# A change to a kernel

A Trainium2 kernel in Tile. Each change is traced through the code before it is run; then its result is given, and at the end why.

## The inputs

From the reference program:

~~~python
D_MODEL = 1024
BATCH = 1
SEQ = 2048
DEPTH = 1
ATTN_HEADS = 8
ATTN_KV_HEADS = 2
ATTN_HEAD_DIM = 64
WINDOW = 128
DN_HEADS = 4
DN_KEY_DIM = 128
DN_VALUE_DIM = 128
CONV_WIDTH = 4
CHUNK = 64
D_FF = 4 * D_MODEL
LN_EPS = 1e-5
RMS_EPS = 1e-6
DEEPNORM_ALPHA = (2 * DEPTH) ** 0.25
DEEPNORM_BETA = (8 * DEPTH) ** -0.25
ATTN_Q_W = ATTN_HEADS * ATTN_HEAD_DIM
ATTN_KV_W = ATTN_KV_HEADS * ATTN_HEAD_DIM
DN_QK_W = DN_HEADS * DN_KEY_DIM
DN_V_W = DN_HEADS * DN_VALUE_DIM
DN_CONV_W = 2 * DN_QK_W + DN_V_W
GATE_W = 2 * D_MODEL
SPLIT_POINTS = (
    ATTN_Q_W,
    ATTN_Q_W + ATTN_KV_W,
    ATTN_Q_W + 2 * ATTN_KV_W,
    ATTN_Q_W + 2 * ATTN_KV_W + DN_CONV_W,
    ATTN_Q_W + 2 * ATTN_KV_W + DN_CONV_W + DN_V_W,
    ATTN_Q_W + 2 * ATTN_KV_W + DN_CONV_W + DN_V_W + DN_HEADS,
    ATTN_Q_W + 2 * ATTN_KV_W + DN_CONV_W + DN_V_W + 2 * DN_HEADS,
)
IN_WIDTH = ATTN_Q_W + 2 * ATTN_KV_W + DN_CONV_W + DN_V_W + 2 * DN_HEADS + GATE_W
_drawn_inputs = setup_inputs
def setup_inputs(seed: int = 0) -> dict:
    key = jax.random.key(seed)
    ks = jax.random.split(key, 16)
    f32 = jnp.float32
    x = jax.random.normal(ks[0], (BATCH, SEQ, D_MODEL), f32)
    w_in = jax.random.normal(ks[1], (DEPTH, D_MODEL, IN_WIDTH), f32) * D_MODEL ** -0.5
    conv_w = jax.random.normal(ks[2], (DEPTH, CONV_WIDTH, DN_CONV_W), f32) * CONV_WIDTH ** -0.5
    attn_sinks = jax.random.normal(ks[3], (DEPTH, ATTN_HEADS), f32) * 0.5
    dn_a_log = jnp.log(jax.random.uniform(ks[4], (DEPTH, DN_HEADS), f32, 1.0, 16.0))
    dt = jnp.exp(jax.random.uniform(ks[5], (DEPTH, DN_HEADS), f32, float(np.log(1e-3)), float(np.log(1e-1))))
    dn_dt_bias = dt + jnp.log(-jnp.expm1(-dt))
    dn_norm_w = 1.0 + 0.02 * jax.random.normal(ks[6], (DEPTH, DN_VALUE_DIM), f32)
    w_attn_out = jax.random.normal(ks[7], (DEPTH, ATTN_Q_W, D_MODEL), f32) * ATTN_Q_W ** -0.5
    w_dn_out = jax.random.normal(ks[8], (DEPTH, DN_V_W, D_MODEL), f32) * DN_V_W ** -0.5
    w_out = jax.random.normal(ks[9], (DEPTH, D_MODEL, D_MODEL), f32) * (D_MODEL ** -0.5 * DEEPNORM_BETA)
    ln1_g = 1.0 + 0.02 * jax.random.normal(ks[10], (DEPTH, D_MODEL), f32)
    ln1_b = 0.02 * jax.random.normal(ks[11], (DEPTH, D_MODEL), f32)
    w_up = jax.random.normal(ks[12], (DEPTH, D_MODEL, D_FF), f32) * D_MODEL ** -0.5
    w_down = jax.random.normal(ks[13], (DEPTH, D_FF, D_MODEL), f32) * (D_FF ** -0.5 * DEEPNORM_BETA)
    ln2_g = 1.0 + 0.02 * jax.random.normal(ks[14], (DEPTH, D_MODEL), f32)
    ln2_b = 0.02 * jax.random.normal(ks[15], (DEPTH, D_MODEL), f32)
    return {"x": x, "w_in": w_in, "conv_w": conv_w, "attn_sinks": attn_sinks,
            "dn_a_log": dn_a_log, "dn_dt_bias": dn_dt_bias, "dn_norm_w": dn_norm_w,
            "w_attn_out": w_attn_out, "w_dn_out": w_dn_out, "w_out": w_out,
            "ln1_g": ln1_g, "ln1_b": ln1_b, "w_up": w_up, "w_down": w_down,
            "ln2_g": ln2_g, "ln2_b": ln2_b}
def setup_inputs(seed=0):
    import zlib
    import numpy as np
    out = dict(_drawn_inputs(seed))
    spreads = {}
    factors = {'attn_sinks': 200.0,
     'dn_a_log': 3.529,
     'dn_norm_w': 26.677,
     'ln1_g': 2.793,
     'ln1_b': 2.695,
     'ln2_g': 23.622,
     'ln2_b': 23.582,
     'w_attn_out': 5.894}
    for name, (base, spread) in spreads.items():
        noise = np.random.default_rng([zlib.crc32(name.encode()), seed]).standard_normal(out[name].shape)
        drawn = base * np.exp(spread * noise) if base else spread * noise
        out[name] = __import__('jax').numpy.asarray(drawn.astype(out[name].dtype))
    for name, factor in factors.items():
        out[name] = (out[name] * factor).astype(out[name].dtype)
    return out
~~~

## The kernel

This version passes the check below. Parts that the changes do not touch are left out, as marked.

~~~python
from contextlib import ExitStack, nullcontext
import concourse.bass as bass
import concourse.tile as tile
from concourse import mybir
from concourse._compat import with_exitstack
from concourse.masks import make_identity
F32 = mybir.dt.float32
F32R = mybir.dt.float32r
AF = mybir.ActivationFunctionType
ALU = mybir.AluOpType
PSUM = bass.MemoryType.PSUM
DRAM = bass.MemoryType.DRAM
P = 128
T = 2048
D = 1024
NK = D // P
TQ = 512
NQ = T // TQ
DFF = 4096
ALPHA = 2.0 ** 0.25
LN_EPS = 1e-5
EPS = 1e-6
NEG = -1e30
COL_AQ, COL_AK, COL_AV = 0, 512, 640
COL_DN, COL_DZ, COL_DB = 768, 2304, 2816
COL_GA, COL_GB = 2824, 3848
def bc(ap, n):
    return ap.unsqueeze(2).to_broadcast([ap.shape[0], ap.shape[1], n])
def bc_mid(ap, n):
    return ap.unsqueeze(1).to_broadcast([ap.shape[0], n, ap.shape[1]])
def flat(ap):
    return ap.rearrange("p a b -> p (a b)")
@with_exitstack
def hybrid_layer(ctx: ExitStack, tc: tile.TileContext, x, w_in, conv_w, sinks, a_log, dt_bias, norm_w,
                 w_attn, w_dn, w_out, ln1_g, ln1_b, w_up, w_down, ln2_g, ln2_b, out):
    nc = tc.nc
    V, A, G, PE = nc.vector, nc.scalar, nc.gpsimd, nc.tensor
    x = x[0]
    out = out[0]
    w_in, w_attn, w_dn, w_out, w_up, w_down = (w[0] for w in (w_in, w_attn, w_dn, w_out, w_up, w_down))
    uid = [0]
    def new(pool, shape, tag, bufs, dt=F32):
        uid[0] += 1
        name = f"{tag}_{uid[0]}"
        n = 1
        for s_ in shape[1:]:
            n *= s_
        if n < 64 and pool in tiny:
            pool = tiny[pool]
        if pool in offchip or n % 32 == 0:
            return pool.tile(shape, dt, tag=tag, name=name, bufs=bufs)
        t = pool.tile([shape[0], -(-n // 32) * 32], dt, tag=tag, name=name, bufs=bufs)[:, 0:n]
        if len(shape) == 2:
            return t
        names = "abc"[0:len(shape) - 1]
        return t.rearrange(f"p ({' '.join(names)}) -> p {' '.join(names)}", **dict(zip(names, shape[1:])))
    offchip = []
    tiny = {}
    dram = ctx.enter_context(tc.tile_pool(name="dram", bufs=1, space=DRAM))
    offchip.append(dram)
    ya_d = [new(dram, [P, 4, TQ], f"ya{q}", 1) for q in range(NQ)]
    yb_d = [new(dram, [P, 4, TQ], f"yb{q}", 1) for q in range(NQ)]
    tg_d = [new(dram, [P, 2 * NK, TQ], f"tg{q}", 1) for q in range(NQ)]
    x1_d = [new(dram, [P, D], f"x1{t}", 1) for t in range(T // P)]
    def pool(stack, name, **kw):
        p_ = stack.enter_context(tc.tile_pool(name=name, bufs=1, reuse_waits="tile", **kw))
        if kw:
            offchip.append(p_)
        return p_
    wpool = pool(ctx, "wpool")
    xpool = pool(ctx, "xpool")
    const = pool(ctx, "const")
    pj = pool(ctx, "pj", space=PSUM)
    WB = 2
    NG = 5
    H_EVAC, H_CONV, H_GRAM, H_BI = 6, 36, 12, 300
    H_INV, H_R, H_VN, H_ST = 11, 8, 8, 8
    H_S, H_T, H_O, H_A0, H_X = 24, 20, 10, 100, 3
    HP = 600
    BI = V
    ST = nc.gpsimd
    BO = nc.sync
    LO = V
    ident = new(const, [P, P], "ident", 1)
    make_identity(nc, ident)
    ctx.enter_context(tc.manual_schedule(engines={mybir.EngineType.PE}))
    def split(raw, hi, lo, lo_eng=None):
        A.activation(hi, raw, AF.Copy)
        (lo_eng or V).tensor_tensor(lo, raw, hi, ALU.subtract)
    wpools = [wpool]
    turn = [0]
    def raw_tile(shape):
        return new(wpools[turn[0] % len(wpools)], [P] + shape, "w", 3 * WB)
    def weights(src, shape, lo_eng=None, load=None):
        raw = raw_tile(shape)
        wp = wpools[turn[0] % len(wpools)]
        turn[0] += 1
        hi = new(wp, [P] + shape, "w", 3 * WB, F32R)
        lo = new(wp, [P] + shape, "w", 3 * WB, F32R)
        with tc.high_priority(offset=HP):
            if load is None:
                nc.sync.dma_start(raw, src)
            else:
                load(raw)
            split(raw, hi, lo, lo_eng)
        return hi, lo
    def acc_bank(shape=(P, TQ)):
        return new(pj, list(shape), "pj", 2)
    def rows(t0):
        return x[t0:t0 + P, :]
    def product(pp, wh, wl, xh, xl, nk, k0=0):
        n = 0
        for k in range(nk):
            for a, b in ((wh, xh), (wh, xl), (wl, xh)):
                PE.matmul(pp, lhsT=a[:, k0 + k, :], rhs=b[k // 4][:, k % 4, :], start=n == 0, stop=n == 3 * nk - 1)
                n += 1
    with ExitStack() as st:
        sb = pool(st, "a_sb")
        late = pool(st, "a_late")
        tiny[sb] = tiny[late] = pool(st, "a_tiny")
        offchip.append(tiny[sb])
        ps = pool(st, "a_ps", space=PSUM)
# ... lines 123 to 126 left out
        def start(gen, wait=0):
            streams.append([gen, wait])
        def tick():
            for s_ in list(streams):
# ... lines 131 to 141 left out
        def drive(*fills):
            for fill in fills:
                for n in fill:
                    for _ in range(n):
                        tick()
        def drain():
            n = 0
            while streams:
                tick()
                n += 1
                assert n < 100000
        def transpose_x(q, kh, dst):
            xh_ = new(xpool, [P, 4, TQ], "xh", 2, F32R)
            xl_ = new(xpool, [P, 4, TQ], "xl", 2, F32R)
            dst[0].append(xh_)
            dst[1].append(xl_)
            for tp in range(2):
                t = raw_tile([2, 4, P])
                turn[0] += 1
                r0 = q * TQ + tp * 256
                with tc.high_priority(offset=HP):
                    nc.sync.dma_start(t.rearrange("p b k c -> p b (k c)"), x[r0:r0 + 256, kh * 512:kh * 512 + 512].rearrange("(b p) c -> p b c", p=P))
                for b in range(2):
                    tb = 2 * tp + b
                    sl = slice(tb * P, (tb + 1) * P)
                    ps_ = new(ps, [P, 4, P], "d", 4)
                    for k in range(4):
                        PE.transpose(ps_[:, k, :], t[:, b, k, :], ident)
                    A.activation(xh_[:, :, sl], ps_, AF.Copy)
                    V.tensor_tensor(xl_[:, :, sl], ps_, xh_[:, :, sl], ALU.subtract)
                    yield H_X
        def only(*gens):
            for gen in gens:
                for n in gen:
                    yield n
# ... lines 177 to 179 left out
        def load_db():
            nc.sync.dma_start(wdb_raw, w_in[:, COL_DB:COL_DB + 8].rearrange("(k p) c -> p k c", p=P))
            split(wdb_raw, wdb[:, :, 0:8], wdb[:, :, 8:16])
        def decay_half(dbp, xt_, kh):
            for k in range(4 * kh, 4 * kh + 4):
                for n in range(2):
# ... lines 186 to 238 left out
        junk = new(sb, [P, P], "junk", 1)
        for q in range(NQ):
            xh, xl = xn
            done = {}
            def count(key):
                done[key] = done.get(key, 0) + 1
            def reached(key, n):
                return lambda: done.get(key, 0) >= n
            def proj(col, evac, lo_eng=G):
                if q == 0:
                    wh, wl = weights(w_in[:, col:col + P].rearrange("(k p) c -> p k c", p=P), [NK, P], lo_eng)
# ... lines 250 to 267 left out
            def small(tag, bufs=1):
                return new(sb, [P, 4, 4], tag, bufs)
            def bank(shape=(P, 4, P)):
                return new(ps, list(shape), "d", 4)
            def t2(dt=F32):
                return new(sb, [P, 4, P], "t2", 6, dt)
            beta, g, gl, neg = small("beta"), small("g"), small("gl"), small("neg")
# ... lines 275 to 277 left out
            def decay_proj():
                yield from decay_half(dbp0, (xh, xl), 1)
                start(decay(dbp0), 6)
                yield 1
# ... lines 282 to 327 left out
            vsc, bb, eqc = small("vsc"), small("bb"), small("eqc")
            def conv(gi, dst, pp):
                cin = new(sb, [P, 3 + TQ], "cin", 2)
                A.activation(cin[:, 3:], pp, AF.Copy)
# ... lines 332 to 340 left out
                V.scalar_tensor_tensor(dst, r(th), 1.0, r(acc), ALU.add, ALU.mult)
            def token_major(src):
                tp = bank()
                for c in range(4):
# ... lines 345 to 358 left out
                def evac(pp):
                    conv((4, 0)[which] + h, dst, pp)
                    start(later(), H_CONV)
# ... lines 362 to 369 left out
                def evac(pp):
                    vf = new(sb, [P, 4, P], "vf", 1)
                    conv(8 + h, vf, pp)
                    start(later(vf), H_CONV)
# ... lines 374 to 376 left out
            def gram():
# ... lines 378 to 382 left out
                V.tensor_scalar(eqc, ssq, EPS * P, 4 * EPS * EPS * P, ALU.mult, ALU.add)
                def halves(c, hp):
                    src = kq[:, 2 * hp:2 * hp + 2, c, :]
                    hi, lo = (t2(F32R).rearrange("p (h w) t -> p h (w t)", h=2) for _ in range(2))
# ... lines 387 to 569 left out
                def evac(pp):
                    tg = new(late, [P, TQ], "tg", 2)
                    A.activation(tg, pp, AF.Tanh, scale=0.5)
                    ST.dma_start(tg_d[q][:, m, :], tg)
# ... lines 574 to 673 left out
            def matrices():
                yield reached("decay", 1)
                yield from decay_matrices()
# ... lines 677 to 714 left out
            drain()
    wpool2 = pool(ctx, "wpool2")
    xpool2 = pool(ctx, "xpool2")
    wpools[:] = [wpool, wpool2]
    def transpose_x1(s, dst, bank):
        for half in range(2):
            p_ = (xpool2, xpool)[half]
            xh = [new(p_, [P, 4, TQ], "xh", 2, F32R) for _ in range(2)]
            xl = [new(p_, [P, 4, TQ], "xl", 2, F32R) for _ in range(2)]
            dst.append((xh, xl))
            for tb in range(4):
                t = raw_tile([D])
                turn[0] += 1
                with tc.high_priority(offset=HP):
                    nc.sync.dma_start(t, x1_d[s * 8 + half * 4 + tb])
                sl = slice(tb * P, (tb + 1) * P)
                for kh in range(2):
                    ps_ = bank((P, 4, P))
                    for k in range(4):
                        PE.transpose(ps_[:, k, :], t[:, (kh * 4 + k) * P:(kh * 4 + k + 1) * P], ident)
                    A.activation(xh[kh][:, :, sl], ps_, AF.Copy)
                    V.tensor_tensor(xl[kh][:, :, sl], ps_, xh[kh][:, :, sl], ALU.subtract)
                    yield
    def layer_norm(pool, r, gt, bt_, mh, dst, stats=None, halves=False, lend=False):
        if stats is None:
            stats = new(pool, [P, 2, 6], "bn", 2)
            for i in range(2):
                V.bn_stats(stats[:, i, :], r[:, i * 512:(i + 1) * 512])
        mv = new(pool, [P, 2], "mv", 2)
        V.bn_aggr(mv, stats.rearrange("p a b -> p (a b)"))
        rs = new(pool, [P, 1], "rs", 2)
        V.tensor_scalar(rs, mv[:, 1:2], LN_EPS, None, ALU.add)
        G.tensor_tensor(rs, rs, mh, ALU.pow)
        if lend:
            V.scalar_tensor_tensor(r, r, mv[:, 0:1], gt, ALU.subtract, ALU.mult)
            A.activation(r, r, AF.Copy, scale=rs)
            G.tensor_tensor(r, r, bt_, ALU.add)
            return ST.dma_start(dst, r)
        parts = [slice(0, 512), slice(512, 1024)] if halves else [slice(0, D)]
        for c in parts:
            V.scalar_tensor_tensor(r[:, c], r[:, c], mv[:, 0:1], gt[:, c], ALU.subtract, ALU.mult)
        for c in parts:
            V.scalar_tensor_tensor(r[:, c], r[:, c], rs, bt_[:, c], ALU.mult, ALU.add)
            (nc.sync if halves else ST).dma_start(dst[:, c], r[:, c])
    with ExitStack() as st:
        sb = pool(st, "b_sb")
        tiny[sb] = pool(st, "b_tiny")
        offchip.append(tiny[sb])
        ps = pool(st, "b_ps", space=PSUM)
        def prepare(q):
            xp = (xpool2, xpool)[q % 2]
            ys = []
            for src in (ya_d[q], yb_d[q]):
                yh = new(xp, [P, 4, TQ], "xh", 2, F32R)
                yl = new(xp, [P, 4, TQ], "xl", 2, F32R)
                for hf in range(2):
                    yr = new(sb, [P, 2, TQ], "yr", 4)
                    if q == 0:
                        with tc.high_priority(offset=HP):
                            loads.append(nc.sync.dma_start(yr, src[:, 2 * hf:2 * hf + 2, :]))
                    else:
                        G.dma_start(yr, src[:, 2 * hf:2 * hf + 2, :])
                    split(yr, yh[:, 2 * hf:2 * hf + 2, :], yl[:, 2 * hf:2 * hf + 2, :])
                ys.append((yh, yl))
            return ys
        norms = []
        loads = []
        ready = prepare(0)
        gt = new(sb, [P, D], "lng", 1)
        G.dma_start(gt, ln1_g[0].partition_broadcast(P))
        bt_ = new(sb, [P, D], "lnb", 1)
        G.dma_start(bt_, ln1_b[0].partition_broadcast(P))
        mh = new(sb, [P, 1], "mh", 1)
        V.memset(mh, -0.5)
        for q in range(NQ):
            t0 = q * TQ
            ys = ready
            mgh = new(sb, [P, NK, TQ], "mgh", 1, F32R)
            mgl = new(sb, [P, NK, TQ], "mgl", 1, F32R)
            for m in range(NK):
                gates = []
                for i in range(2):
                    th = new(sb, [P, TQ], "tg", 6)
                    G.dma_start(th, tg_d[q][:, i * NK + m, :])
                    gates.append(th)
                if m > 0 and norms:
                    r, dst = norms.pop(0)
                    layer_norm(sb, r, gt, bt_, mh, dst)
                if m == 3 and q + 1 < NQ:
                    ready = prepare(q + 1)
                ms = slice(m * P, (m + 1) * P)
                def load_y(raw):
                    wa = w_attn.rearrange("(j t d) c -> j d t c", j=2, t=4)
                    for j in range(2):
                        nc.sync.dma_start(raw[64 * j:64 * j + 64, 0:4, :], wa[j][:, :, ms])
                    nc.sync.dma_start(raw[:, 4:8, :], w_dn[:, ms].rearrange("(k p) c -> p k c", p=P))
                with (tc.issue_after(loads[-1].ins) if q == 0 and m >= 2 else nullcontext()):
                    wh, wl = weights(None, [NK, P], load=load_y)
                mixed = []
                for i in range(2):
# ... lines 815 to 819 left out
                A.activation(mgh[:, m, :], gates[0], AF.Copy, scale=0.5)
                V.scalar_tensor_tensor(mgl[:, m, :], gates[0], 0.5, mgh[:, m, :], ALU.mult, ALU.subtract)
            xt = []
            steps = transpose_x1(0, xt, acc_bank) if q == NQ - 1 else iter(())
            rt = []
            for tb in range(4):
                r = new(sb, [P, D], "r", 4)
                G.dma_start(r, rows(t0 + tb * P))
                rt.append(r)
            for ch in range(2):
                cs = slice(ch * 512, ch * 512 + 512)
                accs = [new(ps, [P, 512], "b", 6) for _ in range(4)]
                for kk in range(4):
                    src = w_out[kk * 256:kk * 256 + 256, cs].rearrange("(k p) c -> p k c", p=P)
                    wh, wl = weights(src, [2, 512])
                    for tb in range(4):
                        if tb % 2 == 0:
                            next(steps, None)
                        ts_ = slice(tb * P, tb * P + P)
                        for k in range(2):
                            kg = 2 * kk + k
# ... lines 841 to 844 left out
            for tb in range(4):
                norms.append((rt[tb], x1_d[q * 4 + tb]))
        while norms:
            r, dst = norms.pop(0)
            layer_norm(sb, r, gt, bt_, mh, dst)
    with ExitStack() as st:
        sb = pool(st, "c_sb")
        tiny[sb] = pool(st, "c_tiny")
        offchip.append(tiny[sb])
        ps = pool(st, "c_ps", space=PSUM)
        gt = new(sb, [P, D], "lng", 1)
        G.dma_start(gt, ln2_g[0].partition_broadcast(P))
        bt_ = new(sb, [P, D], "lnb", 1)
        G.dma_start(bt_, ln2_b[0].partition_broadcast(P))
        mh = new(sb, [P, 1], "mh", 1)
        V.memset(mh, -0.5)
        TS = 1024
        HC = 512
        for s in range(T // TS):
            acc = []
            for tb in range(8):
                r = new(sb, [P, D], "r", 8)
                with (tc.issue_after(store.ins) if s else nullcontext()):
                    G.dma_start(r, x1_d[s * 8 + tb])
                acc.append(r)
            last = s == T // TS - 1
            for hc in range(DFF // HC):
                hh, hl, relus = {}, {}, []
                for m in range(HC // P):
                    c0 = hc * HC + m * P
                    back = 4
                    with (tc.issue_after(relus[-back].ins) if len(relus) >= back else nullcontext()):
                        wh, wl = weights(w_up[:, c0:c0 + P].rearrange("(k p) c -> p k c", p=P), [NK, P])
                    for half in range(2):
                        pp = acc_bank()
                        product(pp, wh, wl, *xt[half], NK)
                        rl = new(sb, [P, 512], "rl", 2)
                        h_ = new(sb, [P, 512], "hh", 10, F32R)
                        l_ = new(sb, [P, 512], "hl", 10, F32R)
                        with tc.high_priority(offset=200):
                            relus.append(A.activation(rl, pp, AF.Relu))
                            A.activation(h_, rl, AF.Square)
                            V.tensor_tensor(rl, rl, rl, ALU.mult)
                            V.tensor_tensor(l_, rl, h_, ALU.subtract)
                        hh[m, half], hl[m, half] = h_, l_
                xt_next = []
                steps = transpose_x1(s + 1, xt_next, lambda sh: new(ps, list(sh), "dn", 6)) if hc == DFF // HC - 1 and not last else iter(())
                def down(ch, tb, wd):
                    cs = slice(ch * 512, ch * 512 + 512)
                    half, sl = tb // 4, slice((tb % 4) * P, (tb % 4 + 1) * P)
                    pp = new(ps, [P, 512], "dn", 6)
                    n = 0
                    for k in range(4):
                        wh, wl = wd[k // 2]
                        for a, b in ((hh, wh), (hh, wl), (hl, wh)):
                            PE.matmul(pp, lhsT=a[k, half][:, sl], rhs=b[:, k % 2, :], start=n == 0, stop=n == 11)
                            n += 1
                    V.scalar_tensor_tensor(acc[tb][:, cs], acc[tb][:, cs], ALPHA if hc == 0 else 1.0, pp, ALU.mult, ALU.add)
                def down_weights(ch):
                    cs = slice(ch * 512, ch * 512 + 512)
                    r0 = hc * HC
                    return [weights(w_down[r0 + kk * 256:r0 + kk * 256 + 256, cs].rearrange("(k p) c -> p k c", p=P), [2, 512])
                            for kk in range(2)]
                if hc < DFF // HC - 1:
                    for ch in range(2):
                        wd = down_weights(ch)
                        for tb in range(8):
                            down(ch, tb, wd)
                else:
                    wd = [down_weights(0), down_weights(1)]
                    for tb in range(8):
                        stats = new(sb, [P, 2, 6], "bn", 2)
                        for ch in range(2):
                            next(steps, None)
                            down(ch, tb, wd[ch])
                            V.bn_stats(stats[:, ch, :], acc[tb][:, ch * 512:ch * 512 + 512])
                        t0 = s * TS + tb * P
                        store = layer_norm(sb, acc[tb], gt, bt_, mh, out[t0:t0 + P, :], stats, last and tb == 7, not last)
                    xt = xt_next
_INS = ["x", "w_in", "conv_w", "attn_sinks", "dn_a_log", "dn_dt_bias", "dn_norm_w", "w_attn_out", "w_dn_out", "w_out",
        "ln1_g", "ln1_b", "w_up", "w_down", "ln2_g", "ln2_b"]
_OUTS = [((1, 2048, 1024), "float32")]
def kernel(**inputs):
# ... lines 928 to 934 left out
    for name in _INS:
        a = _np.ascontiguousarray(inputs[name])
        arrays[f"in_{name}_dram"] = a
        args.append(nc.dram_tensor(f"in_{name}_dram", a.shape, _mybir.dt.from_np(a.dtype), kind="ExternalInput").ap())
    for i, (shape, dtype) in enumerate(_OUTS):
        dt = _mybir.dt.from_np(_np.dtype(dtype))
        args.append(nc.dram_tensor(f"out_{i}_dram", shape, dt, kind="ExternalOutput").ap())
# ... lines 942 to 947 left out
~~~

## The check

Each version is built for the chip and then run in the instruction-level simulator with its race detector on. The run must end, and the outputs must be finite and agree with the reference within bounds. A version can fail by a data race, a semaphore race, a deadlock, NaN or inf, wrong values, a read of memory that it has not written, or a refusal by the build. The simulator fills memory that was never written with NaN and refuses most reads of bytes that still belong to an earlier tile. Tile gives a tile its slot at its first write; tiles of one tag take their slots in the order in which the code first writes them, while other ready work may be reordered; a deadlock over slots is found when the kernel is built. The race detector takes semaphore waits and drains, with what follows from them, as order. Queue order serves between TensorE's matmuls and transposes, except in the row-tile case below; on another engine it does not order a compute instruction's write after an earlier compute instruction's read, whatever the distance. It also counts as data races, when nothing orders them, two engines on one PSUM bank and 32-partition quadrant, reads included; two matmuls from different row tiles of one tiling mode into one bank and quadrant; and two Pool instructions in which different Q7 cores both read or both write the same 16 partitions, the cores being counted from each operand's start partition. A wait on an engine's compute instruction covers its earlier compute instructions. Most reads of SBUF or PSUM bytes last written under another tensor's name are refused, padding included.

## Change 1, to the kernel above

~~~diff
--- before.py
+++ after.py
@@ -151,8 +151,8 @@
                 n += 1
                 assert n < 100000
         def transpose_x(q, kh, dst):
-            xh_ = new(xpool, [P, 4, TQ], "xh", 2, F32R)
-            xl_ = new(xpool, [P, 4, TQ], "xl", 2, F32R)
+            xp = new(xpool, [P, 2, 4, TQ], f"x{2 + kh}", 1, F32R)
+            xh_, xl_ = xp[:, 0], xp[:, 1]
             dst[0].append(xh_)
             dst[1].append(xl_)
             for tp in range(2):
@@ -715,93 +715,138 @@
             drain()
     wpool2 = pool(ctx, "wpool2")
     xpool2 = pool(ctx, "xpool2")
+    xpool3 = pool(ctx, "xpool3")
+    rpool = pool(ctx, "rpool")
+    lnpool = pool(ctx, "lnpool")
+    lnt = pool(ctx, "lnt")
+    offchip.append(lnt)
     wpools[:] = [wpool, wpool2]
-    def transpose_x1(s, dst, bank):
-        for half in range(2):
-            p_ = (xpool2, xpool)[half]
-            xh = [new(p_, [P, 4, TQ], "xh", 2, F32R) for _ in range(2)]
-            xl = [new(p_, [P, 4, TQ], "xl", 2, F32R) for _ in range(2)]
-            dst.append((xh, xl))
-            for tb in range(4):
-                t = raw_tile([D])
-                turn[0] += 1
-                with tc.high_priority(offset=HP):
-                    nc.sync.dma_start(t, x1_d[s * 8 + half * 4 + tb])
-                sl = slice(tb * P, (tb + 1) * P)
-                for kh in range(2):
-                    ps_ = bank((P, 4, P))
-                    for k in range(4):
-                        PE.transpose(ps_[:, k, :], t[:, (kh * 4 + k) * P:(kh * 4 + k + 1) * P], ident)
-                    A.activation(xh[kh][:, :, sl], ps_, AF.Copy)
-                    V.tensor_tensor(xl[kh][:, :, sl], ps_, xh[kh][:, :, sl], ALU.subtract)
-                    yield
-    def layer_norm(pool, r, gt, bt_, mh, dst, stats=None, halves=False, lend=False):
+    x1t_d = [new(dram, [P, 2, 2, 4, TQ], f"x1t{s}", 1) for s in range(2)]
+    xsum_d = [new(dram, [P, 4, 4 * TQ], f"xsum{s}", 1) for s in range(2)]
+    def slot(dt=F32R):
+        t = new(wpools[turn[0] % 2], [P, 2, TQ], "w", 3 * WB, dt)
+        turn[0] += 1
+        return t
+    def xslot(i, shape=(2, 4, TQ), dt=F32R):
+        p_ = (xpool2, xpool2, xpool, xpool, xpool3, xpool3, xpool3)[i]
+        return new(p_, [P] + list(shape), f"x{i}", 1, dt)
+    def row_tile():
+        return new(rpool, [P, D], "r", 4)
+    def layer_norm(r, gt, bt_, mh, dst, stats=None, halves=False):
         if stats is None:
-            stats = new(pool, [P, 2, 6], "bn", 2)
+            stats = new(lnt, [P, 2, 6], "bn", 2)
             for i in range(2):
                 V.bn_stats(stats[:, i, :], r[:, i * 512:(i + 1) * 512])
-        mv = new(pool, [P, 2], "mv", 2)
+        mv = new(lnt, [P, 2], "mv", 2)
         V.bn_aggr(mv, stats.rearrange("p a b -> p (a b)"))
-        rs = new(pool, [P, 1], "rs", 2)
+        rs = new(lnt, [P, 1], "rs", 2)
         V.tensor_scalar(rs, mv[:, 1:2], LN_EPS, None, ALU.add)
         G.tensor_tensor(rs, rs, mh, ALU.pow)
-        if lend:
-            V.scalar_tensor_tensor(r, r, mv[:, 0:1], gt, ALU.subtract, ALU.mult)
-            A.activation(r, r, AF.Copy, scale=rs)
-            G.tensor_tensor(r, r, bt_, ALU.add)
-            return ST.dma_start(dst, r)
         parts = [slice(0, 512), slice(512, 1024)] if halves else [slice(0, D)]
         for c in parts:
             V.scalar_tensor_tensor(r[:, c], r[:, c], mv[:, 0:1], gt[:, c], ALU.subtract, ALU.mult)
         for c in parts:
             V.scalar_tensor_tensor(r[:, c], r[:, c], rs, bt_[:, c], ALU.mult, ALU.add)
             (nc.sync if halves else ST).dma_start(dst[:, c], r[:, c])
+    def block_sums(t, b11, b12, b21, b22, eng):
+        eng.tensor_tensor(t[:, 0], b12, b11, ALU.subtract)
+        eng.tensor_tensor(t[:, 1], b22, b12, ALU.subtract)
+        eng.tensor_tensor(t[:, 3], b22, t[:, 0], ALU.subtract)
+        eng.tensor_tensor(t[:, 2], b21, t[:, 3], ALU.subtract)
+    def x_sums(s, tile_, n):
+        for c in range(4 * TQ // n):
+            cs = slice(c * n, c * n + n)
+            t = tile_(c)
+            nc.sync.dma_start(t, x1t_d[s].rearrange("p a b k t -> p (a b) (k t)")[:, :, cs])
+            yield
+            block_sums(t, t[:, 0], t[:, 1], t[:, 2], t[:, 3], G)
+            ST.dma_start(xsum_d[s][:, :, cs], t)
+            yield
+    SEVEN = (("A11", "B11", "X"), ("S1", "T1", "Z"), ("S2", "T2", "X"), ("A12", "B21", "Y"),
+             ("S3", "T3", "X"), ("S4", "B22", "Z"), ("A22", "T4", "X"))
+    LEFT = [a for a, _, _ in SEVEN]
+    RIGHT = [b for _, b, _ in SEVEN]
+    HOME = {"B11": 0, "T1": 1, "T2": 2, "T3": 3, "B21": 4, "B22": 5, "T4": 6}
+    SUMS = {"T1": 0, "T3": 1, "T4": 2, "T2": 3}
+    def x_operand(s, name, dst, raws, lo_eng=None):
+        t = xslot(HOME[name])
+        if name in SUMS:
+            src = xsum_d[s][:, SUMS[name], :]
+        else:
+            src = x1t_d[s][:, int(name[1]) - 1, int(name[2]) - 1].rearrange("p k t -> p (k t)")
+        hi, lo = (t[:, i].rearrange("p k t -> p (k t)") for i in range(2))
+        for i, raw in enumerate(raws):
+            cs = slice(i * D, i * D + D)
+            nc.sync.dma_start(raw, src[:, cs])
+            split(raw, hi[:, cs], lo[:, cs], lo_eng)
+        dst[name] = (hi, lo)
+    xops = [{}, {}]
+    norms = []
+    gt = new(lnpool, [P, D], "lng", 1)
+    bt_ = new(lnpool, [P, D], "lnb", 1)
+    mh = new(lnt, [P, 1], "mh", 1)
     with ExitStack() as st:
         sb = pool(st, "b_sb")
-        tiny[sb] = pool(st, "b_tiny")
-        offchip.append(tiny[sb])
         ps = pool(st, "b_ps", space=PSUM)
         def prepare(q):
-            xp = (xpool2, xpool)[q % 2]
             ys = []
-            for src in (ya_d[q], yb_d[q]):
-                yh = new(xp, [P, 4, TQ], "xh", 2, F32R)
-                yl = new(xp, [P, 4, TQ], "xl", 2, F32R)
+            for i, src in enumerate((ya_d[q], yb_d[q])):
+                t = xslot(2 * (q % 2) + i)
+                yh, yl = t[:, 0], t[:, 1]
                 for hf in range(2):
-                    yr = new(sb, [P, 2, TQ], "yr", 4)
+                    hs = slice(2 * hf, 2 * hf + 2)
+                    raw = stage[:, 2 * i + hf]
                     if q == 0:
                         with tc.high_priority(offset=HP):
-                            loads.append(nc.sync.dma_start(yr, src[:, 2 * hf:2 * hf + 2, :]))
+                            loads.append(nc.sync.dma_start(raw, src[:, hs, :]))
                     else:
-                        G.dma_start(yr, src[:, 2 * hf:2 * hf + 2, :])
-                    split(yr, yh[:, 2 * hf:2 * hf + 2, :], yl[:, 2 * hf:2 * hf + 2, :])
+                        G.dma_start(raw, src[:, hs, :])
+                    split(raw, yh[:, hs, :], yl[:, hs, :])
                 ys.append((yh, yl))
             return ys
-        norms = []
+        stage = xslot(5, (4, 2, TQ), F32)
+        turned = []
         loads = []
         ready = prepare(0)
-        gt = new(sb, [P, D], "lng", 1)
         G.dma_start(gt, ln1_g[0].partition_broadcast(P))
-        bt_ = new(sb, [P, D], "lnb", 1)
         G.dma_start(bt_, ln1_b[0].partition_broadcast(P))
-        mh = new(sb, [P, 1], "mh", 1)
         V.memset(mh, -0.5)
+        tgs = xslot(4, (8, TQ), F32)
+        tgn = 0
+        def turn_rows(r, t):
+            s, th, tb = t // 8, t // 4 % 2, t % 4
+            for kh in range(2):
+                ps_ = acc_bank((P, 4, P))
+                for k in range(4):
+                    PE.transpose(ps_[:, k, :], r[:, (kh * 4 + k) * P:(kh * 4 + k + 1) * P], ident)
+                xt = new(sb, [P, 4, P], "xt", 2)
+                A.activation(xt, ps_, AF.Copy)
+                G.dma_start(x1t_d[s][:, kh, th, :, tb * P:tb * P + P], xt)
         for q in range(NQ):
             t0 = q * TQ
             ys = ready
-            mgh = new(sb, [P, NK, TQ], "mgh", 1, F32R)
+            lastq = q == NQ - 1
+            mgh = xslot(6, (NK, TQ))
             mgl = new(sb, [P, NK, TQ], "mgl", 1, F32R)
+            if q == NQ - 1:
+                sums = x_sums(0, lambda c: stage[:, 2 * (c % 2):2 * (c % 2) + 2].rearrange("p a b t -> p (a b) t"), TQ)
             for m in range(NK):
                 gates = []
                 for i in range(2):
-                    th = new(sb, [P, TQ], "tg", 6)
+                    th = tgs[:, tgn % 8, :]
+                    tgn += 1
                     G.dma_start(th, tg_d[q][:, i * NK + m, :])
                     gates.append(th)
                 if m > 0 and norms:
-                    r, dst = norms.pop(0)
-                    layer_norm(sb, r, gt, bt_, mh, dst)
-                if m == 3 and q + 1 < NQ:
+                    r, t = norms.pop(0)
+                    layer_norm(r, gt, bt_, mh, x1_d[t])
+                    turned.append((r, t, m + 2))
+                if turned and turned[0][2] <= m:
+                    turn_rows(*turned.pop(0)[:2])
+                if m == 3 and not lastq:
                     ready = prepare(q + 1)
+                if lastq:
+                    next(sums, None)
                 ms = slice(m * P, (m + 1) * P)
                 def load_y(raw):
                     wa = w_attn.rearrange("(j t d) c -> j d t c", j=2, t=4)
@@ -810,7 +855,6 @@
                     nc.sync.dma_start(raw[:, 4:8, :], w_dn[:, ms].rearrange("(k p) c -> p k c", p=P))
                 with (tc.issue_after(loads[-1].ins) if q == 0 and m >= 2 else nullcontext()):
                     wh, wl = weights(None, [NK, P], load=load_y)
-                mixed = []
                 for i in range(2):
                     yh, yl = ys[i]
                     pp = new(ps, [P, TQ], "b", 6)
@@ -819,11 +863,16 @@
                 V.tensor_tensor(gates[0], gates[0], gates[1], ALU.add)
                 A.activation(mgh[:, m, :], gates[0], AF.Copy, scale=0.5)
                 V.scalar_tensor_tensor(mgl[:, m, :], gates[0], 0.5, mgh[:, m, :], ALU.mult, ALU.subtract)
-            xt = []
-            steps = transpose_x1(0, xt, acc_bank) if q == NQ - 1 else iter(())
+            while turned:
+                turn_rows(*turned.pop(0)[:2])
+            early = iter(("B11", "T1", "T2", "T3", "B21")) if lastq else iter(())
+            ne = 0
+            if lastq:
+                for _ in sums:
+                    pass
             rt = []
             for tb in range(4):
-                r = new(sb, [P, D], "r", 4)
+                r = row_tile()
                 G.dma_start(r, rows(t0 + tb * P))
                 rt.append(r)
             for ch in range(2):
@@ -832,9 +881,11 @@
                 for kk in range(4):
                     src = w_out[kk * 256:kk * 256 + 256, cs].rearrange("(k p) c -> p k c", p=P)
                     wh, wl = weights(src, [2, 512])
+                    name = next(early, None)
+                    if name:
+                        x_operand(0, name, xops[0], [flat(stage[:, 2 * (ne % 2) + i]) for i in range(2)])
+                        ne += 1
                     for tb in range(4):
-                        if tb % 2 == 0:
-                            next(steps, None)
                         ts_ = slice(tb * P, tb * P + P)
                         for k in range(2):
                             kg = 2 * kk + k
@@ -843,84 +894,274 @@
                 for tb in range(4):
                     V.scalar_tensor_tensor(rt[tb][:, cs], rt[tb][:, cs], ALPHA, accs[tb], ALU.mult, ALU.add)
             for tb in range(4):
-                norms.append((rt[tb], x1_d[q * 4 + tb]))
-        while norms:
-            r, dst = norms.pop(0)
-            layer_norm(sb, r, gt, bt_, mh, dst)
+                norms.append((rt[tb], q * 4 + tb))
+    NG = DFF // TQ
+    NP = DFF // 256
+    h_d = [[new(dram, [P, 2, 7, 2, 256], f"h{g}_{s}", 1) for s in range(2)] for g in range(NG)]
+    wsum_d = [new(dram, [P, 4, 2, TQ], f"ws{g}", 1) for g in range(NG)]
+    fps = pool(ctx, "f_ps", space=PSUM)
+    wd = [[[w_down[g * TQ:(g + 1) * TQ, :].rearrange("(k i p) (j c) -> i j p k c", k=2, i=2, j=2)[i, j] for j in range(2)] for i in range(2)]
+          for g in range(NG)]
+    def up_weights(p, dst):
+        r = [slot(F32) for _ in range(2)]
+        for i in range(2):
+            c0 = p * 256 + i * P
+            nc.sync.dma_start(r[i].rearrange("p a (k c) -> p (a k) c", c=P), w_up[:, c0:c0 + P].rearrange("(k p) c -> p k c", p=P))
+        yield
+        a11, a12, a21, a22 = r[0][:, 0, :], r[0][:, 1, :], r[1][:, 0, :], r[1][:, 1, :]
+        s = slot(F32)
+        s3, s1 = s[:, 0, :], s[:, 1, :]
+        def part(name, src):
+            t = slot()
+            dst[name] = (t[:, 0, :], t[:, 1, :])
+            split(src, t[:, 0, :], t[:, 1, :])
+        part("A11", a11)
+        V.tensor_tensor(s1, a21, a22, ALU.add)
+        yield
+        part("S1", s1)
+        V.tensor_tensor(s3, a11, a21, ALU.subtract)
+        yield
+        V.tensor_tensor(a11, s1, a11, ALU.subtract)
+        part("S2", a11)
+        yield
+        part("A12", a12)
+        yield
+        V.tensor_tensor(a12, a12, a11, ALU.subtract)
+        part("S3", s3)
+        yield
+        part("S4", a12)
+        yield
+        part("A22", a22)
+        yield
+    def down_sums():
+        for g in range(NG):
+            for k in range(2):
+                for ch in range(2):
+                    t = row_tile().rearrange("p (n c) -> p n c", n=4)
+                    cs = slice(ch * 256, ch * 256 + 256)
+                    for i in range(2):
+                        for j in range(2):
+                            nc.sync.dma_start(t[:, 2 * i + j, :], wd[g][i][j][:, k, cs])
+                    yield
+                    block_sums(t, t[:, 0], t[:, 1], t[:, 2], t[:, 3], G)
+                    ST.dma_start(wsum_d[g][:, :, k, cs], t)
+                    yield
+    def late_rows(r0):
+        xin = row_tile()
+        nc.sync.dma_start(xin, x1_d[r0])
+        yield
+        xout = row_tile().rearrange("p (h k c) -> p h k c", h=2, k=4)
+        for kh in range(2):
+            ps_ = acc_bank((P, 4, P))
+            for k in range(4):
+                PE.transpose(ps_[:, k, :], xin[:, (kh * 4 + k) * P:(kh * 4 + k + 1) * P], ident)
+            A.activation(xout[:, kh], ps_, AF.Copy)
+            ST.dma_start(x1t_d[1][:, kh, 1, :, r0 % 4 * P:r0 % 4 * P + P], xout[:, kh])
+            yield
+    def hidden(g, tq, dst):
+        s, u = tq // 2, tq % 2
+        for i, name in enumerate(LEFT):
+            if i % 2 == 0:
+                raw = slot(F32)
+                n = min(2, len(LEFT) - i)
+                nc.sync.dma_start(raw[:, 0:n], h_d[g][s][:, u, i:i + n].rearrange("p n k c -> p n (k c)"))
+            t = slot()
+            dst[name] = (t[:, 0, :], t[:, 1, :])
+            split(raw[:, i % 2], t[:, 0, :], t[:, 1, :])
+            yield
+    dx = []
+    dn = [0]
+    def down_operand(g, i, dst, raw):
+        name = RIGHT[i]
+        o = dn[0] % 8
+        dn[0] += 1
+        while len(dx) <= o // 2:
+            dx.append(xslot(len(dx), (2, 2, 2, TQ)))
+        t = dx[o // 2][:, o % 2]
+        if name in SUMS:
+            load = lambda raw: nc.sync.dma_start(raw, wsum_d[g][:, SUMS[name]])
+        else:
+            load = lambda raw: nc.sync.dma_start(raw, wd[g][int(name[1]) - 1][int(name[2]) - 1])
+        load(raw)
+        for k in range(2):
+            split(raw[:, k], t[:, 0, k], t[:, 1, k], G)
+        dst[name] = (t[:, 0], t[:, 1])
+    def side_work():
+        rest = list(norms)
+        for r, t in rest:
+            layer_norm(r, gt, bt_, mh, x1_d[t])
+            yield
+            yield
+        for r, t in rest:
+            yield from late_rows(t)
+        yield
+        yield from x_sums(1, lambda c: row_tile().rearrange("p (n c) -> p n c", n=4), 256)
+        yield from down_sums()
+    bops, hops = {}, {}
     with ExitStack() as st:
-        sb = pool(st, "c_sb")
-        tiny[sb] = pool(st, "c_tiny")
-        offchip.append(tiny[sb])
-        ps = pool(st, "c_ps", space=PSUM)
-        gt = new(sb, [P, D], "lng", 1)
-        G.dma_start(gt, ln2_g[0].partition_broadcast(P))
-        bt_ = new(sb, [P, D], "lnb", 1)
-        G.dma_start(bt_, ln2_b[0].partition_broadcast(P))
-        mh = new(sb, [P, 1], "mh", 1)
-        V.memset(mh, -0.5)
-        TS = 1024
-        HC = 512
-        for s in range(T // TS):
-            acc = []
-            for tb in range(8):
-                r = new(sb, [P, D], "r", 8)
-                with (tc.issue_after(store.ins) if s else nullcontext()):
-                    G.dma_start(r, x1_d[s * 8 + tb])
-                acc.append(r)
-            last = s == T // TS - 1
-            for hc in range(DFF // HC):
-                hh, hl, relus = {}, {}, []
-                for m in range(HC // P):
-                    c0 = hc * HC + m * P
-                    back = 4
-                    with (tc.issue_after(relus[-back].ins) if len(relus) >= back else nullcontext()):
-                        wh, wl = weights(w_up[:, c0:c0 + P].rearrange("(k p) c -> p k c", p=P), [NK, P])
-                    for half in range(2):
-                        pp = acc_bank()
-                        product(pp, wh, wl, *xt[half], NK)
-                        rl = new(sb, [P, 512], "rl", 2)
-                        h_ = new(sb, [P, 512], "hh", 10, F32R)
-                        l_ = new(sb, [P, 512], "hl", 10, F32R)
-                        with tc.high_priority(offset=200):
-                            relus.append(A.activation(rl, pp, AF.Relu))
-                            A.activation(h_, rl, AF.Square)
-                            V.tensor_tensor(rl, rl, rl, ALU.mult)
-                            V.tensor_tensor(l_, rl, h_, ALU.subtract)
-                        hh[m, half], hl[m, half] = h_, l_
-                xt_next = []
-                steps = transpose_x1(s + 1, xt_next, lambda sh: new(ps, list(sh), "dn", 6)) if hc == DFF // HC - 1 and not last else iter(())
-                def down(ch, tb, wd):
-                    cs = slice(ch * 512, ch * 512 + 512)
-                    half, sl = tb // 4, slice((tb % 4) * P, (tb % 4 + 1) * P)
-                    pp = new(ps, [P, 512], "dn", 6)
-                    n = 0
+        sb = pool(st, "u_sb")
+        wops = {}
+        for _ in up_weights(0, wops):
+            pass
+        for name in ("B22", "T4"):
+            x_operand(0, name, xops[0], [flat(slot(F32)) for _ in range(2)])
+        side = side_work()
+        for s in range(2):
+            xo = xops[s]
+            for p in range(NP):
+                wo = wops
+                wops = {}
+                turn_over = s == 0 and p == NP - 1
+                final = s == 1 and p == NP - 1
+                wsteps = hidden(0, 0, hops) if final else up_weights((p + 1) % NP, wops)
+                banks = {b: new(fps, [P, TQ], b, 2) for b in "XYZ"}
+                kept, h = {}, {}
+                g, k2 = p // 2, p % 2
+                def tile_c():
+                    return new(sb, [P, TQ], "c", 11)
+                def keep(name, bank):
+                    kept[name] = tile_c()
+                    A.activation(kept[name], bank, AF.Copy)
+                def out_block(name, bank, other):
+                    c = h[name] = tile_c()
+                    if other is None:
+                        A.activation(c, bank, AF.Relu)
+                    else:
+                        V.tensor_tensor(c, bank, kept[other], ALU.add)
+                        A.activation(c, c, AF.Relu)
+                    A.activation(c, c, AF.Square)
+                def store(name, t):
+                    ST.dma_start(h_d[g][s][:, :, LEFT.index(name), k2, :], t.rearrange("p (u c) -> p u c", u=2))
+                for n, (a, b, bank) in enumerate(SEVEN):
+                    dst = banks[bank]
+                    ah, al = wo[a]
+                    bh, bl = xo[b]
+                    first = n in (0, 1, 3)
                     for k in range(4):
-                        wh, wl = wd[k // 2]
-                        for a, b in ((hh, wh), (hh, wl), (hl, wh)):
-                            PE.matmul(pp, lhsT=a[k, half][:, sl], rhs=b[:, k % 2, :], start=n == 0, stop=n == 11)
-                            n += 1
-                    V.scalar_tensor_tensor(acc[tb][:, cs], acc[tb][:, cs], ALPHA if hc == 0 else 1.0, pp, ALU.mult, ALU.add)
-                def down_weights(ch):
-                    cs = slice(ch * 512, ch * 512 + 512)
-                    r0 = hc * HC
-                    return [weights(w_down[r0 + kk * 256:r0 + kk * 256 + 256, cs].rearrange("(k p) c -> p k c", p=P), [2, 512])
-                            for kk in range(2)]
-                if hc < DFF // HC - 1:
-                    for ch in range(2):
-                        wd = down_weights(ch)
-                        for tb in range(8):
-                            down(ch, tb, wd)
-                else:
-                    wd = [down_weights(0), down_weights(1)]
-                    for tb in range(8):
-                        stats = new(sb, [P, 2, 6], "bn", 2)
-                        for ch in range(2):
-                            next(steps, None)
-                            down(ch, tb, wd[ch])
-                            V.bn_stats(stats[:, ch, :], acc[tb][:, ch * 512:ch * 512 + 512])
-                        t0 = s * TS + tb * P
-                        store = layer_norm(sb, acc[tb], gt, bt_, mh, out[t0:t0 + P, :], stats, last and tb == 7, not last)
-                    xt = xt_next
+                        ks = slice(k * P, k * P + P)
+                        xs = slice(k * TQ, k * TQ + TQ)
+                        for m, (l, r) in enumerate(((ah, bh), (ah, bl), (al, bh))):
+                            PE.matmul(dst, lhsT=l[:, ks], rhs=r[:, xs], start=first and k == 0 and m == 0,
+                                      stop=k == 3 and m == 2, skip_group_check=not first)
+                    if n == 0:
+                        keep("P1", dst)
+                    elif n == 1:
+                        keep("P5", dst)
+                    elif n == 2:
+                        keep("U2", dst)
+                    elif n == 3:
+                        out_block("A11", dst, "P1")
+                        store("A11", h["A11"])
+                    elif n == 4:
+                        out_block("A22", dst, "P5")
+                        store("A22", h["A22"])
+                    elif n == 5:
+                        out_block("A21", dst, "U2")
+                        s1, s2 = tile_c(), tile_c()
+                        V.tensor_tensor(s1, h["A21"], h["A22"], ALU.add)
+                        store("S1", s1)
+                        V.tensor_tensor(h["A21"], h["A11"], h["A21"], ALU.subtract)
+                        store("S3", h["A21"])
+                        V.tensor_tensor(s2, s1, h["A11"], ALU.subtract)
+                        store("S2", s2)
+                    else:
+                        out_block("A12", dst, None)
+                        store("A12", h["A12"])
+                        s4 = tile_c()
+                        V.tensor_tensor(s4, h["A12"], s2, ALU.subtract)
+                        store("S4", s4)
+                    next(wsteps, None)
+                    if n in (2, 5):
+                        next(side, None)
+                    if turn_over:
+                        x_operand(1, b, xops[1], [row_tile() for _ in range(2)], G if n % 2 else V)
+                    if final:
+                        for i in {0: (0, 1), 1: (2, 3), 2: (4, 5), 4: (6,)}.get(n, ()):
+                            down_operand(0, i, bops, row_tile().rearrange("p (k c) -> p k c", k=2))
+                for _ in wsteps:
+                    pass
+        for _ in side:
+            pass
+    with ExitStack() as st:
+        sb = pool(st, "d_sb")
+        acc = {}
+        def tiles_of(tq):
+            return [8 * (tq // 2) + 4 * half + 2 * (tq % 2) + j for half in range(2) for j in range(2)]
+        def load_acc(tq):
+            big = xslot(3 + tq, (4, D), F32) if tq else None
+            for i, t in enumerate(tiles_of(tq)):
+                acc[t] = big[:, i, :] if tq else row_tile()
+                nc.sync.dma_start(acc[t], x1_d[t])
+        touched = set()
+        def add(t, ch, bank):
+            cs = slice(ch * TQ, ch * TQ + TQ)
+            V.scalar_tensor_tensor(acc[t][:, cs], acc[t][:, cs], 1.0 if (t, ch) in touched else ALPHA, bank, ALU.mult, ALU.add)
+            touched.add((t, ch))
+        gt = new(lnpool, [P, D], "lng", 1)
+        nc.sync.dma_start(gt, ln2_g[0].partition_broadcast(P))
+        bt_ = new(lnpool, [P, D], "lnb", 1)
+        nc.sync.dma_start(bt_, ln2_b[0].partition_broadcast(P))
+        def norm_out(t):
+            r = acc[t]
+            junk = new(sb, [P, D], "junk", 2)
+            st_ = new(lnt, [P, 4], "st", 4)
+            A.activation(junk, r, AF.Copy, accum_out=st_[:, 0:1])
+            V.tensor_scalar(st_[:, 1:2], st_[:, 0:1], -1.0 / D, None, ALU.mult)
+            A.activation(junk, r, AF.Square, bias=st_[:, 1:2], accum_out=st_[:, 2:3])
+            V.tensor_scalar(st_[:, 3:4], st_[:, 2:3], 1.0 / D, LN_EPS, ALU.mult, ALU.add)
+            G.tensor_tensor(st_[:, 3:4], st_[:, 3:4], mh, ALU.pow)
+            V.scalar_tensor_tensor(r, r, st_[:, 1:2], gt, ALU.add, ALU.mult)
+            A.activation(r, r, AF.Copy, scale=st_[:, 3:4])
+            G.tensor_tensor(r, r, bt_, ALU.add)
+            nc.sync.dma_start(out[t * P:t * P + P, :], r)
+        load_acc(0)
+        for g in range(NG):
+            bo = bops
+            bops = {}
+            last = g == NG - 1
+            for tq in range(4):
+                ho = hops
+                hops = {}
+                if g == 0 and tq < 3:
+                    load_acc(tq + 1)
+                hsteps = hidden(g + (tq + 1) // 4, (tq + 1) % 4, hops) if not (last and tq == 3) else iter(())
+                xb = [new(*((pj, [P, TQ], "pj", 2) if tq % 2 else (fps, [P, TQ], "X", 2))) for _ in range(2)]
+                zb = [new(fps, [P, TQ], "Z", 2) for _ in range(2)]
+                yb = [new(fps, [P, TQ], "Y", 2) for _ in range(2)]
+                banks = {"X": xb, "Y": yb, "Z": zb}
+                stats = [new(lnt, [P, 2, 6], f"bl{j}", 1) for j in range(2)] if last and tq == 3 else None
+                for n, (a, b, bank) in enumerate(SEVEN):
+                    ah, al = ho[a]
+                    bh, bl = bo[b]
+                    first = n in (0, 1, 3)
+                    for j in range(2):
+                        dst = banks[bank][j]
+                        for k in range(2):
+                            ks = slice(k * 256 + j * P, k * 256 + j * P + P)
+                            for m, (l, r) in enumerate(((ah, bh), (ah, bl), (al, bh))):
+                                PE.matmul(dst, lhsT=l[:, ks], rhs=r[:, k], start=first and k == 0 and m == 0,
+                                          stop=k == 1 and m == 2, skip_group_check=not first)
+                        t1, t2 = tiles_of(tq)[j], tiles_of(tq)[2 + j]
+                        t, ch = ((t1, 0), (t2, 1), (t1, 1), (t1, 0), (t2, 1), (t1, 1), (t2, 0))[n]
+                        add(t, ch, dst)
+                        if last and n == 5:
+                            norm_out(t1)
+                        if stats and n == 4:
+                            V.bn_stats(stats[j][:, 1, :], acc[t2][:, TQ:])
+                        if last and n == 6:
+                            if stats:
+                                V.bn_stats(stats[j][:, 0, :], acc[t2][:, 0:TQ])
+                                layer_norm(acc[t2], gt, bt_, mh, out[t2 * P:t2 * P + P, :], stats[j], True)
+                            else:
+                                norm_out(t2)
+                    next(hsteps, None)
+                    if not last:
+                        if tq == 1 and n == 3:
+                            down_operand(g + 1, 0, bops, new(sb, [P, 2, TQ], "dr", 3))
+                        if tq == 3 and n < 6:
+                            down_operand(g + 1, n + 1, bops, new(sb, [P, 2, TQ], "dr", 3))
+                for _ in hsteps:
+                    pass
 _INS = ["x", "w_in", "conv_w", "attn_sinks", "dn_a_log", "dn_dt_bias", "dn_norm_w", "w_attn_out", "w_dn_out", "w_out",
         "ln1_g", "ln1_b", "w_up", "w_down", "ln2_g", "ln2_b"]
 _OUTS = [((1, 2048, 1024), "float32")]
~~~

### Trace

1. The hunks in order.
 - `transpose_x`: xh and xl become halves of one tile `x2` or `x3` in `xpool` (16 KiB each).
 - New pools `xpool3`, `rpool`, `lnpool` and `lnt`, and DRAM tiles `x1t_d` and `xsum_d`. `transpose_x1` and the `lend` path of `layer_norm` go.
 - New helpers `block_sums`, `x_sums` and `x_operand`, with the tables `SEVEN`, `HOME` and `SUMS`.
 - Phase b: `stage` (x5), `tgs` (x4), `mgh` (x6), `turn_rows`, and early operands in the last q.
 - New DRAM tiles `h_d` and `wsum_d`, PSUM pool `f_ps` (X, Y, Z, two banks each), and generators `up_weights`, `down_sums`, `late_rows`, `hidden` and `side_work`.
 - Phase u: 2 × 16 trips of seven products. Phase d: 8 × 4 trips of seven products.

2. Does the merged x tile alter slot release in the first phase? Before, `xh` and `xl` had two slots each, 32 KiB in all, one pair per kh. Now `x2` and `x3` hold the same 32 KiB, one tile per kh. If the left-out loop of `proj` reads hi and lo of each k within three matmuls, as the printed `product` does, the merged release comes about where the later of the two came. Lines of `proj` and `query` are left out; nothing printed separates the two.

3. Is the seven-product algebra right? `block_sums` gives t0 = B12−B11, t1 = B22−B12, t3 = B22−t0 and t2 = B21−t3, matching T1:0, T3:1, T2:3, T4:2. `up_weights` gives S1 = A21+A22, S3 = A11−A21, S2 = S1−A11 and S4 = A12−S2. T4 has the opposite sign from the usual form, and X accumulates it with plus. The outputs are Y+P1, X+P5 (n=4), Z+U2 (n=5) and X (n=6), all four blocks correct. In phase d the target list `((t1, 0), (t2, 1), (t1, 1), (t1, 0), (t2, 1), (t1, 1), (t2, 0))` adds the same sums, and `touched` applies ALPHA once per half.

4. PSUM: `pj` has 2 banks and `f_ps` 6, so 8 in all; `b_ps` is closed before. The Trainium skill's PSUM page says a matmul without `first_mm` adds where the written bit is set. X starts at n=0 and continues at n=2, 4 and 6 in its own bank, so no other group's start clears it.

5. Space in phase u, the parts that are printed: wpool and wpool2 49152, xpool and xpool2 65536, xpool3 49152, rpool 16384, lnpool 8192, `c` 11 × 2048 = 22528, ident 512. The sum is 211456 bytes. With 32-byte padding `lnt` adds 544 (bn 128, mv 64, rs 64, mh 32, st 128, bl 128), giving 212000 against about 208 KiB. Any other `const` tiles are not printed. The margin is thin, but the sum shows no overflow.

6. Can the weight slots lock? Each `up_weights` takes 10 slots, 5 per pool of 6. At the start of a trip, pool 1 holds A11, S2, S3 and A22; r1' and A11' fill it; S2' follows product n=0's last read of A11. Pool 0 holds S1, A12 and S4; r0', s' and S1' fill it; A12' follows n=1. `hidden` takes 11, so the pools swap each trip, at most four old tiles are in one pool, and they are freed in the order of the products. No cycle.

7. Who writes `xsum_d[0]` before it is read? In the last q, `x_sums(0, ..., TQ)` has 4 chunks of 2 yields; eight m trips advance it and `for _ in sums: pass` finishes it before the `early` operands. `x1t_d[0]` holds rows 0 to 7, turned by the end of q=2's m loop (`while turned`). Closed.

8. Who writes `xsum_d[1]`, and when is it read? The writer is `x_sums(1, ..., 256)` inside `side_work`, which advances within the s loops only at `if n in (2, 5): next(side, None)`, two steps per p. The reader is `x_operand(1, b, ...)` under `turn_over`, at s=0, p = NP−1 = 15.

9. Count the yields ahead of it. `norms` holds 4 rows at the end, since q=2's four were popped at m=1..4 of q=3. Each takes two yields: 8. Each `late_rows` yields 1 + 2 = 3: 12 more, 20. The bare `yield` makes 21. `x_sums` has 2048/256 = 8 chunks with a yield after the load and one after the store: 16 more, ending at 37.

10. Advance it. Trips p=0..14 make 30 steps. Step 22 loads chunk 0, step 23 stores it; steps 25, 27 and 29 store chunks 1, 2 and 3; step 30 only loads chunk 4. At p=15, n=0 reads B11 from `x1t_d[1]`, complete since step 20. At n=1 no side step happens, and T1 is fetched: `src = xsum_d[s][:, SUMS[name], :]`, with raw 0 taking columns 0..1023 and raw 1 columns 1024..2047. Chunks 4 to 7 are exactly columns 1024..2047, and none has been stored.

11. Could something else close the gap? `for _ in side: pass` stands after both s loops. No other `next(side` is printed, and the code of this phase is printed whole. Tile takes dependencies from the order in which the code traces instructions, so the later stores are ordered behind this read as a write after a read. No reordering puts the data there first. `xsum_d[1]` has its own DRAM tag with no other writer, so these bytes are untouched. The read is unwritten on every schedule. T2 at n=2 sees only chunk 4 added (step 31), and T3 and T4 also lack chunks 5 to 7.

12. Other places. `wsum_d[0]` is wanted at the last p of s=1: 62 steps precede that trip, and group 0's sums end at step 45, so it is ready. The `dx` ring of 8 with 7 operands per g overwrites each entry after its product: at g=0, tq=3, n=0, operand 1 of g=1 goes to entry 0, whose last reader is that n=0 product. `acc` takes x4 to x6 after phase u has finished with them. The Pool operands in `block_sums` and the G splits are all in SBUF, which that engine may access.

13. Ranking: the thin space margin is only possible, while the unwritten half of `xsum_d[1]` is certain once the run reaches s=0, p=15. The forecast is a read of DRAM never written, met first by T1's second load.

Verdict before the run: it reads memory that it has not written, or goes out of bounds (chance of passing: 4 in 100).

### Result

The version produced NaN or inf.

~~~text
NonfiniteError: xsum1_2160_11556 has 131072 nan elements, 100%
~~~

## Trying a fix

Step 10 found this fault: `xsum1` is `xsum_d[1]`, and 131072 elements are 128 partitions by 1024 columns, the unwritten chunks 4 to 7 in T1's second load. The repair must run all 37 side steps before p=15, where `n in (2, 5)` gives 30.

~~~diff
--- before.py
+++ after.py
@@ -1072,5 +1072,5 @@
                         store("S4", s4)
                     next(wsteps, None)
-                    if n in (2, 5):
+                    if n in (2, 5) or (s == 0 and n == 3):
                         next(side, None)
                     if turn_over:
~~~

Three steps in each of the 15 earlier trips make 45, so chunk 7's store, step 37, precedes T1. No tile is added. At the turnover a sum tile of `down_sums` now spans one `x_operand` between n=2 and n=3, leaving three of the four row slots for its two tiles. Sixteen extra steps keep the parity in s=1. The remaining risk is a fault in phase d, or the tolerance on the seven-product sums, hidden so far. Chance of passing: 77 in 100.

The patched version passed the check.

The run confirms the patch cures the fault: step 37 now falls in p=12. It was not run on a chip. "before p=15" is too early a deadline: T1 is read at n=1 of p=15, so a step at its n=0 would also count. The patch gives each trip of s=0 three side steps where it had two. Advancing at n=0 instead was another place. The row-slot forecast raised no refusal.

## Why change 1 failed

The deciding rule is from the code: a generator emits its stores only when it is advanced, so here the read was emitted before the stores, and Tile orders them as they were traced.

Before the change these lines were safe for two reasons. The operands went from `x1_d` through `transpose_x1` straight into tiles, with no DRAM sums between. Its 16 yields were met by 16 calls of `next(steps, None)` in the last `hc`.

A chip would be harmed too (not run): it would take whatever those DRAM bytes held as half of T1.

The trace in hindsight. The trace's forecast was right. Steps 8 to 10 decided it, and recounted, their numbers hold. The checker reported the unwritten bytes as NaN.

Step 2 rests partly on left-out lines (`proj`, `query`), and step 5 on the left-out lines holding no other `const` tiles. The failing result reaches the run, so the build's slot and space checks (steps 5 and 6) raised no refusal. Step 12's `wsum_d[0]` lies past the point where that run stopped. The patched version passed, with the sums of group 0 still ending at step 45, but 78 steps now precede the last trip of s=1, so step 12's own count of 62 was not run.

To carry over. When a change hands the filling of a buffer to a generator advanced a fixed number of times per loop trip, count its yields up to the last needed store and compare them with the advances before the first read, piece by piece.
